# A change to a kernel

A Trainium2 kernel in raw Bass. Each change is traced through the code before it is run; then its result is given, and at the end why.

## The inputs

From the reference program:

~~~python
D_MODEL = 1024
BATCH = 1
SEQ = 256
DEPTH = 2
D_MIX = D_MODEL
MLSTM_HEADS = 4
MLSTM_DQK = D_MODEL // 8
MLSTM_DV = D_MODEL // 8
MLSTM_WIDTH = MLSTM_HEADS * MLSTM_DV
CONV_WIDTH = D_MIX - MLSTM_WIDTH
CONV_K = 3
CHUNK = 64
N_GROUPS = 4
EXPERTS_PER_GROUP = 4
TOP_K = 2
D_EXPERT = D_MODEL // 2
ALPHA = (2 * DEPTH) ** 0.25
BETA = (8 * DEPTH) ** -0.25
LN_EPS = 1e-5
IN_SIZES = (MLSTM_HEADS * MLSTM_DQK, MLSTM_HEADS * MLSTM_DQK, MLSTM_WIDTH, MLSTM_WIDTH,
            MLSTM_HEADS, MLSTM_HEADS, CONV_WIDTH, CONV_WIDTH, CONV_WIDTH)
D_IN = sum(IN_SIZES)
kernel_name = 'hybrid_mlstm_shortconv_hiermoe_deepnorm_adaln'
_drawn_inputs = setup_inputs
def setup_inputs(seed: int = 0) -> dict:
    key = jax.random.key(seed)
    ks = jax.random.split(key, 24)
    nrm = jax.random.normal
    H = MLSTM_HEADS
    G, E, F = N_GROUPS, EXPERTS_PER_GROUP, D_EXPERT
    x = nrm(ks[0], (BATCH, SEQ, D_MODEL), jnp.float32)
    c = nrm(ks[1], (BATCH, D_MODEL), jnp.float32)
    w_ada = nrm(ks[2], (DEPTH, D_MODEL, 6 * D_MODEL)) * (0.2 * D_MODEL ** -0.5)
    b_ada = 0.02 * nrm(ks[3], (DEPTH, 6 * D_MODEL))
    w_in = nrm(ks[4], (DEPTH, D_MODEL, D_IN)) * D_MODEL ** -0.5
    b_i = 0.1 * nrm(ks[5], (DEPTH, H))
    b_f = jnp.linspace(3.0, 6.0, H)[None, :] + 0.1 * nrm(ks[6], (DEPTH, H))
    b_gates = jnp.concatenate([b_i, b_f], axis=-1)
    mh_norm_w = 1.0 + 0.02 * nrm(ks[7], (DEPTH, MLSTM_WIDTH))
    w_conv = nrm(ks[8], (DEPTH, CONV_K, CONV_WIDTH)) * CONV_K ** -0.5
    w_out = nrm(ks[9], (DEPTH, D_MIX, D_MODEL)) * (BETA * D_MIX ** -0.5)
    ln1_g = 1.0 + 0.02 * nrm(ks[10], (DEPTH, D_MODEL))
    ln1_b = 0.02 * nrm(ks[11], (DEPTH, D_MODEL))
    w_grp = nrm(ks[12], (DEPTH, D_MODEL, G)) * D_MODEL ** -0.5
    b_grp = 0.01 * nrm(ks[13], (DEPTH, G))
    w_router = nrm(ks[14], (DEPTH, D_MODEL, G * E)) * D_MODEL ** -0.5
    b_router = 0.01 * nrm(ks[15], (DEPTH, G * E))
    w_gate = nrm(ks[16], (DEPTH, G, E, D_MODEL, F)) * D_MODEL ** -0.5
    w_up = nrm(ks[17], (DEPTH, G, E, D_MODEL, F)) * D_MODEL ** -0.5
    w_down = nrm(ks[18], (DEPTH, G, E, F, D_MODEL)) * (BETA * F ** -0.5)
    ln2_g = 1.0 + 0.02 * nrm(ks[19], (DEPTH, D_MODEL))
    ln2_b = 0.02 * nrm(ks[20], (DEPTH, D_MODEL))
    return {'x': x, 'c': c, 'w_ada': w_ada, 'b_ada': b_ada, 'w_in': w_in, 'b_gates': b_gates,
            'mh_norm_w': mh_norm_w, 'w_conv': w_conv, 'w_out': w_out, 'ln1_g': ln1_g,
            'ln1_b': ln1_b, 'w_grp': w_grp, 'b_grp': b_grp, 'w_router': w_router,
            'b_router': b_router, 'w_gate': w_gate, 'w_up': w_up, 'w_down': w_down,
            'ln2_g': ln2_g, 'ln2_b': ln2_b}
def setup_inputs(seed=0):
    import zlib
    import numpy as np
    out = dict(_drawn_inputs(seed))
    spreads = {}
    factors = {'mh_norm_w': 8.0, 'b_grp': 23.018, 'b_router': 20.486}
    for name, (base, spread) in spreads.items():
        noise = np.random.default_rng([zlib.crc32(name.encode()), seed]).standard_normal(out[name].shape)
        drawn = base * np.exp(spread * noise) if base else spread * noise
        out[name] = jnp.asarray(drawn.astype(out[name].dtype))
    for name, factor in factors.items():
        out[name] = (out[name] * factor).astype(out[name].dtype)
    return out
~~~

## The kernel

This version passes the check below. Parts that the changes do not touch are left out, as marked.

~~~python
from contextlib import ExitStack
import concourse.bass as bass
from concourse import mybir
ACT = mybir.ActivationFunctionType
ALU = mybir.AluOpType
AX = mybir.AxisListType
F32 = mybir.dt.float32
BF16 = mybir.dt.bfloat16
I32 = mybir.dt.int32
P = 128
HEADS = 4
EPS = 1e-5
CAP = 64
MASKED = -1e30
def trunk_kernel(nc, x, c, w_ada, b_ada, w_in, b_gates, mh_norm_w, w_conv, w_out, ln1_g, ln1_b,
                 w_grp, b_grp, w_router, b_router, w_gate, w_up, w_down, ln2_g, ln2_b, out):
    _, SEQ, D = x.shape
    DEPTH = w_in.shape[0]
    G, E, _, F = w_gate.shape[1:]
    T = SEQ // P
    KC = D // P
    FC = F // P
    DK = D // 8
    WM = HEADS * DK
    CH = WM // P
    EXPERTS = G * E
    PAIRS = EXPERTS // 2
# ... lines 28 to 32 left out
    RING = 6
    COLS = 512
    ADA1, PROJ, ADA2, WOUT, ADA3, MOE = 0, 4, 11, 15, 17, 21
# ... lines 36 to 43 left out
    with ctx:
# ... lines 45 to 48 left out
        bank = [ctx.enter_context(nc.psum_tensor(f"bank{i}", [P, COLS], F32)) for i in range(8)]
        ring = [sb(f"ring{i}", [P, KC, COLS]) for i in range(RING)]
        w_gates_sb = sb("w_gates_sb", [P, DEPTH, KC, 8])
        w_route_sb = sb("w_route_sb", [P, DEPTH, KC, G + EXPERTS])
        ident = sb("ident", [P, P])
        causal = sb("causal", [P, 3 * P])
        before = sb("before", [P, P])
# ... lines 56 to 65 left out
        b_route_col = sb("b_route_col", [G + EXPERTS, DEPTH])
# ... lines 67 to 73 left out
        mod = sb("mod", [P, 4, KC])
        part = sb("part", [P, 2, COLS])
        X = sb("X", [P, T, D])
        uT = sb("uT", [P, KC, SEQ])
        qT = sb("qT", [P, HEADS, SEQ])
# ... lines 79 to 87 left out
        hb = sb("hb", [P, T, WM])
# ... lines 89 to 107 left out
        tmp = sb("tmp", [P, COLS])
        logT = sb("logT", [G + EXPERTS, SEQ])
        logit = sb("logit", [P, T, G + EXPERTS])
        gmax = sb("gmax", [P, T, 1])
        grp1 = sb("grp1", [P, T, G])
        ew = sb("ew", [P, T, G, E])
# ... lines 114 to 121 left out
        dif = sb("dif", [P, T, G + 1])
        dexp = sb("dexp", [P, T, G + 1])
        wsum = sb("wsum", [P, T, 3])
        both = sb("both", [P, T, E])
        wboth = sb("wboth", [P, T, E])
        comb = sb("comb", [P, T, EXPERTS])
        mask = sb("mask", [P, T, EXPERTS])
        pos = sb("pos", [P, T, EXPERTS])
        pmax = sb("pmax", [P, 1])
        pall = sb("pall", [1, 1])
# ... lines 132 to 142 stand in the diff
        cols_landed = sem("cols_landed")
        small_landed = [sem(f"small_landed{l}") for l in range(DEPTH)]
        route_landed = sem("route_landed")
# ... lines 146 to 166 left out
        class ExpertSems:
            def __init__(self, tag):
# ... lines 169 to 171 left out
                self.xg_act = sem(f"xg_act{tag}")
                self.xg_dve = sem(f"xg_dve{tag}")
                self.gate = sem(f"gate_done{tag}")
                self.up = sem(f"up_done{tag}")
# ... lines 176 to 180 left out
                self.cTc = sem(f"combineT_copied{tag}")
                self.down = sem(f"down_done{tag}")
                self.dn_act = sem(f"down_act{tag}")
                self.dn_dve = sem(f"down_dve{tag}")
                self.added = sem(f"pair_added{tag}")
        main = ExpertSems("")
        over = [ExpertSems(f"_over{l}") for l in range(DEPTH)]
        over_landed = [[sem(f"over_landed{l}_{j}") for j in range(6)] for l in range(DEPTH)]
# ... lines 189 to 199 left out
        def slot(l, u):
            return (l * UNITS + u) % RING
        def arrived(eng, l, u, more=0):
            eng.wait_ge(landed[slot(l, u)], 16 * ((l * UNITS + u) // RING + 1) + 16 * more)
        def blocks_before(u):
            return [4, 8, 10, 12, 16, 20, 24][u]
        def released(eng, l, u):
            if u in ADA_UNIT:
                eng.wait_ge(ada_sum, 12 * l + ADA_UNIT.index(u) + 1)
            elif u < ADA2:
                eng.wait_ge(proj_done, NBLK * l + blocks_before(u - PROJ))
            elif u < MOE:
                eng.wait_ge(mix_done, 4 * l + 2 * (u - WOUT) + 2)
            else:
                pair, j = divmod(u - MOE, 6)
                expert_released(eng, PAIRS * l + pair, j)
        def expert_released(eng, n, j):
            if j < 4:
                eng.wait_ge((main.gate, main.up)[j // 2], 2 * n + j % 2 + 1)
            else:
                eng.wait_ge(main.down, 3 * n + 2 * (j % 2) + 1)
        def expert_dma(eng, l, p, j, s, signal):
            first = l * EXPERTS + 2 * p
            both = slice(first, first + 2) if isinstance(first, int) else bass.ds(first, 2)
            src = (wg_all, wu_all, wd_all)[j // 2][:, both, j % 2, :]
            dst = ring[s][:, :, :].rearrange("p (e r) n -> p e (r n)", e=2)
            eng.dma_start(dst, src).then_inc(signal, 16)
        def rows_of(c):
            return slice(c // 4 * COLS + c % 4, (c // 4 + 1) * COLS, 4)
        def load_gates(eng, l):
            eng.dma_start(b_gates_col[:, l:l + 1], b_gates[l].rearrange("(k a) -> k a", a=1)).then_inc(small_landed[l], 16)
            eng.dma_start(w_gates_sb[:, l, :, :], w_in[l].rearrange("(k p) n -> p k n", p=P)[:, :, COL_GATES:COL_GATES + 8]).then_inc(small_landed[l], 16)
        block = ctx.enter_context(nc.Block())
        @block.sync
        def _(sp):
            sp.dma_start(c_rows, c.rearrange("a (k p) -> (a k) p", p=P)).then_inc(c_landed, 16)
            for l in range(DEPTH):
                sp.dma_start(b_ada_rows[:, l, :], b_ada[l].rearrange("(k p) -> k p", p=P)).then_inc(cols_landed, 16)
                sp.dma_start(w_conv_rows[:, l, :], w_conv[l].rearrange("k (c p) -> (k c) p", p=P)).then_inc(cols_landed, 16)
                sp.dma_start(b_moe_rows[:, l, :], b_ada[l, 3 * D:5 * D].rearrange("(r n) -> r n", n=COLS)).then_inc(cols_landed, 16)
            for l in range(DEPTH):
                for u in range(MOE):
                    if l == 0 and u == PROJ:
                        for t in range(T):
                            sp.dma_start(X[:, t, :], x[0, t * P:(t + 1) * P, :]).then_inc(x_landed, 16)
                    if l * UNITS + u >= RING:
# ... lines 246 to 257 stand in the diff
                with sp.If(more != 0):
                    sp.wait_ge(main.down, 3 * PAIRS * (l + 1))
                    with sp.Fori(0, ROUNDS - 1) as r:
                        with sp.Fori(0, PAIRS) as p:
                            for j in range(6):
                                sp.wait_ge(over[l].down, 3 * (r * PAIRS + p))
                                expert_dma(sp, l, p, j, slot(l, MOE + j), over_landed[l][j])
                    sp.wait_ge(over[l].down, 3 * (ROUNDS - 1) * PAIRS)
            for t in range(T):
                sp.wait_ge(x_ready, 2 * T * (DEPTH - 1) + T + t + 1)
                sp.dma_start(out[0, t * P:(t + 1) * P, :], X[:, t, :]).then_inc(stored, 16)
            sp.wait_ge(stored, 16 * T)
        @block.gpsimd
        def _(pool):
# ... lines 272 to 274 left out
            def load_rows(l, which):
                g, b = ((ln1_g, ln1_b), (ln2_g, ln2_b))[which]
                gt = (2, 5)[which]
                pool.dma_start(gate_row[:, which, :], b_ada[l, gt * D:(gt + 1) * D].partition_broadcast(P)).then_inc(rows_landed, 16)
                pool.dma_start(ln_g[:, which, :], g[l].partition_broadcast(P)).then_inc(rows_landed, 16)
# ... lines 280 to 285 stand in the diff
            pool.memset(before[:, :], 1.0).then_inc(const_step, 1)
            pool.memset(ones[:, :], 1.0).then_inc(const_step, 1)
            pool.memset(pick_i[:, :], 0.0).then_inc(const_step, 1)
# ... lines 289 to 304 left out
            pool.iota(slots[:, :], pattern=[[1, CAP]], base=0, channel_multiplier=0,
                      allow_small_or_imprecise_dtypes=True).then_inc(const_step, 1)
            pool.iota(prefer[:, :], pattern=[[-1, G]], base=G, channel_multiplier=0,
# ... lines 308 to 310 left out
            for l in range(DEPTH):
                if l:
                    pool.wait_ge(x_ready, 2 * T * l)
# ... lines 314 to 319 stand in the diff
                n = 12 * l + i
                if i >= 2:
                    pe.wait_ge(ada_part, n - 1)
                arrived(pe, l, ADA_UNIT[i])
                w = ring[slot(l, ADA_UNIT[i])]
                for kc in range(KC):
# ... lines 326 to 329 left out
            def ada_extract(l, i):
# ... lines 331 to 333 left out
                else:
                    for q in range(4):
                        cols = slice(q, COLS, 4) if i >= 4 else slice(q * P, (q + 1) * P)
# ... lines 337 to 339 left out
            def ada_units(l, first, n):
                for i in range(first, first + n):
                    ada_unit(l, i)
                    if i > first:
                        ada_extract(l, i - 1)
                ada_extract(l, first + n - 1)
            def transpose_x(ready, value, step, cols):
                for t in range(T):
                    pe.wait_ge(ready, value + t * step)
                    for kc in range(KC):
# ... lines 350 to 359 left out
            def proj_channels(l, u, b0):
                arrived(pe, l, PROJ + u)
                w = ring[slot(l, PROJ + u)]
                for q in range(4):
                    wait_block(l, b0 + q)
                    for kc in range(KC):
                        last = pe.matmul(bank[4 + (b0 + q) % 4][:, 0:SEQ], w[:, kc, q * P:(q + 1) * P],
                                         uT[:, kc, :], start=(kc == 0), stop=(kc == KC - 1))
                    last.then_inc(proj_done, 1)
            def proj_tokens(l, u, b0):
                arrived(pe, l, PROJ + u)
                w = ring[slot(l, PROJ + u)]
                for t in range(T):
                    wait_block(l, b0 + t)
                    for kc in range(KC):
                        last = pe.matmul(bank[4 + (b0 + t) % 4][:, :], uT[:, kc, t * P:(t + 1) * P],
                                         w[:, kc, :], start=(kc == 0), stop=(kc == KC - 1))
# ... lines 377 to 382 stand in the diff
                                         X[:, t, rows_of(kc)], disp[b][:, t, :],
# ... lines 384 to 395 stand in the diff
            def hidden_T(S, n):
                pe.wait_ge(S.hh, n + 1)
                for f in range(FC):
                    last = pe.transpose(bank[6][:, f * P:(f + 1) * P], hh[:, f // 2 * SEQ + f % 2:(f // 2 + 1) * SEQ:2],
                                        ident[:, :])
                last.then_inc(S.hT, 1)
            def combine_T(S, n, b):
                pe.wait_ge(S.dispw, n + 1)
                for t in range(T):
                    last = pe.transpose(bank[7][:, t * P:(t + 1) * P], dispw[b][:, t, :], ident[:, :])
                last.then_inc(S.cT, 1)
            def down(S, n, s, here):
                def part_of(h, half):
                    for i in range(2):
                        f = 2 * h + i
                        for j in range(2):
                            last = pe.matmul(bank[6 + half][CAP * j:CAP * (j + 1), :], hhT[:, f, CAP * j:CAP * (j + 1)],
                                             ring[s[h]][:, 4 * j + 2 * i + half, :],
                                             start=(f == 0), stop=(f == FC - 1), tile_position=(0, CAP * j))
                    return last
                pe.wait_ge(S.hTc, n + 1)
                here(0)
                part_of(0, 0)
                pe.wait_ge(S.cTc, n + 1)
                part_of(0, 1).then_inc(S.down, 1)
# ... lines 421 to 455 stand in the diff
            pe.wait_ge(cols_landed, 16 * 3 * DEPTH)
            for i in range(DEPTH):
                pe.transpose(bank[7][:, 64 * i:64 * i + NMOD], b_ada_rows[:, i, :], ident[0:NMOD, 0:NMOD])
# ... lines 459 to 464 left out
            for l in range(DEPTH):
# ... lines 466 to 473 left out
                for kc in range(KC):
                    last = pe.matmul(bank[3][0:8, 0:SEQ], w_gates_sb[:, l, kc, :], uT[:, kc, :],
                                     start=(kc == 0), stop=(kc == KC - 1))
# ... lines 477 to 522 left out
                for half in range(2):
                    arrived(pe, l, WOUT + half)
                    w = ring[slot(l, WOUT + half)]
                    for t in range(T):
                        for kc in range(KC):
                            last = pe.matmul(bank[2 * t + half][:, :], mixT[:, kc, t * P:(t + 1) * P], w[:, kc, :],
                                             start=(kc == 0), stop=(kc == KC - 1))
# ... lines 530 to 534 left out
                pe.wait_ge(route_landed, 16 * 6 * DEPTH)
                for kc in range(KC):
                    last = pe.matmul(bank[6][0:G + EXPERTS, 0:SEQ], w_route_sb[:, l, kc, :], uT[:, kc, :],
                                     start=(kc == 0), stop=(kc == KC - 1))
                last.then_inc(logT_done, 1)
                for b in range(4):
                    pe.matmul(bank[b][:, :], zeros[:, 0:P], zeros[:, :], start=True, stop=False, skip_group_check=True)
                pe.wait_ge(logT_copied, l + 1)
                for t in range(T):
                    last = pe.transpose(bank[6][:, 32 * t:32 * t + G + EXPERTS], logT[:, t * P:(t + 1) * P],
                                        ident[0:G + EXPERTS, 0:G + EXPERTS])
# ... lines 546 to 549 left out
                pe.matmul(bank[6][:, 0:EXPERTS], before[:, :], mask[:, 0, :], start=True, stop=True)
                pe.matmul(bank[6][:, EXPERTS:2 * EXPERTS], ones[:, :], mask[:, 0, :], start=True, stop=False)
                pe.matmul(bank[6][:, EXPERTS:2 * EXPERTS], before[:, :], mask[:, 1, :],
                          start=False, stop=True).then_inc(pos_done, 1)
                ada_extract(l, GATE2)
                ada_extract(l, GATE2 + 1)
                gather(main, PAIRS * l, 0)
# ... lines 557 to 568 stand in the diff
                    s = [slot(l, MOE + j) for j in range(6)]
                    with pe.Fori(0, ROUNDS - 1) as r:
                        with pe.Fori(0, PAIRS) as p:
                            n = r * PAIRS + p
                            gather(S, n, 0)
# ... lines 574 to 585 stand in the diff
        def _(act):
            steps = [0]
            def link(ins):
                steps[0] += 1
                ins.then_inc(act_step, 1)
                act.wait_ge(act_step, steps[0])
            def ada_copies(l, first, n):
                for i in range(first, first + n):
# ... lines 594 to 597 left out
            def modulate(l, which):
                for kc in (2, 3, 6, 7):
                    act.wait_ge(xT_ready, 8 * l + 4 * which + kc // 2 + 1)
                    act.activation(uT[:, kc, :], bank[kc // 2][:, (kc % 2) * SEQ:(kc % 2 + 1) * SEQ], ACT.Identity,
                                   bias=mod[:, 2 * which, kc:kc + 1], scale=mod[:, 2 * which + 1, kc:kc + 1]).then_inc(uT_act, 1)
            def rsqrt(first, n, ready, value, done):
                act.wait_ge(ready, value)
                link(act.activation(lnv[:, first:first + n], var[:, first:first + n], ACT.Ln))
# ... lines 606 to 615 stand in the diff
                act.wait_ge(S.gate, 2 * n + 2)
                act.wait_ge(S.hh, n)
                act.activation(sg, bank[4][:, :], ACT.Silu).then_inc(S.sg, 1)
            def copies(S, n):
                act.wait_ge(S.hT, n + 1)
                act.activation(hb[:, 0, :], bank[6][:, :], ACT.Copy).then_inc(S.hTc, 1)
                act.wait_ge(S.down, 3 * n + 2)
                act.activation(dn[:, 0:COLS], bank[6][:, :], ACT.Copy).then_inc(S.dn_act, 1)
            load_gates(act, 0)
            act.wait_ge(cT_ready, 1)
            for kc in range(KC):
                last = act.activation(cond[:, kc, :], bank[6][:, 256 + kc:257 + kc].to_broadcast([P, 32]), ACT.Silu)
            last.then_inc(cond_ready, 1)
# ... lines 629 to 645 stand in the diff
                link(act.activation(gate_ln, gate_neg, ACT.Exp))
                act.activation(gate_ln, gate_ln, ACT.Ln, bias=1.0).then_inc(ln_ready, 1)
                for b in range(8):
                    act.wait_ge(proj_done, NBLK * l + b + 1)
                    act.activation((qT, kT)[b // 4][:, b % 4, :], bank[4 + b % 4][:, 0:SEQ], ACT.Copy).then_inc(proj_act, 1)
# ... lines 651 to 677 left out
                ada_copies(l, 9, 1)
                act.wait_ge(mod_ready, 2 * l + 2)
                modulate(l, 1)
# ... lines 681 to 703 stand in the diff
                    if l + 1 < DEPTH:
                        ada_copies(l + 1, t, 1)
                    ln_rsqrt(l, 1, t)
        @block.vector
        def _(dve):
# ... lines 709 to 713 left out
            def modulate(l, which):
                for kc in (0, 1, 4, 5):
                    dve.wait_ge(xT_ready, 8 * l + 4 * which + kc // 2 + 1)
                    dve.tensor_scalar(uT[:, kc, :], bank[kc // 2][:, (kc % 2) * SEQ:(kc % 2 + 1) * SEQ],
                                      mod[:, 2 * which + 1, kc:kc + 1], mod[:, 2 * which, kc:kc + 1],
                                      ALU.mult, ALU.add).then_inc(uT_dve, 1)
            def newton(first, n, ready, value):
                dve.wait_ge(ready, value)
                link(dve.tensor_tensor(nt[:, first:first + n], rstd[:, first:first + n], rstd[:, first:first + n], ALU.mult))
                link(dve.tensor_tensor(nt[:, first:first + n], nt[:, first:first + n], var[:, first:first + n], ALU.mult))
                link(dve.tensor_scalar(nt[:, first:first + n], nt[:, first:first + n], -0.5, 1.5, ALU.mult, ALU.add))
                link(dve.tensor_tensor(rstd[:, first:first + n], rstd[:, first:first + n], nt[:, first:first + n], ALU.mult))
            def gate_rows(l, which, i0):
                for half in range(2):
                    dve.wait_ge(ada_ext, 12 * l + i0 + half + 1)
                    cols = slice(half * COLS, (half + 1) * COLS)
                    dve.scalar_tensor_tensor(out=gate_row[:, which, cols], in0=bank[4 + half][:, :], scalar=1.0,
                                             in1=gate_row[:, which, cols], op0=ALU.add, op1=ALU.add).then_inc(gate_row_ready, 1)
            def shift_scale(l):
                dve.wait_ge(ada_ext, 12 * l + 10)
                dve.tensor_tensor(mod[:, 2, :], bank[6][:, 2 * KC:3 * KC], b_ada_col[:, l, 3 * KC:4 * KC], ALU.add)
                dve.scalar_tensor_tensor(out=mod[:, 3, :], in0=bank[6][:, 4 * KC:5 * KC], scalar=1.0,
                                         in1=b_ada_col[:, l, 4 * KC:5 * KC], op0=ALU.add, op1=ALU.add).then_inc(mod_ready, 1)
            def residual_norm(l, which, between=None):
                def add(t, half):
                    if which == 0:
                        dve.wait_ge(mix_done, 4 * l + 2 * half + t + 1)
                    elif half == 0 and t == 0:
                        dve.wait_ge(y_done, l + 1)
                    cols = slice(half * COLS, (half + 1) * COLS)
                    link(dve.tensor_tensor(tmp[:, :], bank[2 * t + half][:, :], gate_row[:, which, cols], ALU.mult))
                    link(dve.scalar_tensor_tensor(out=X[:, t, cols], in0=X[:, t, cols], scalar=ALPHA,
                                                  in1=tmp[:, :], op0=ALU.mult, op1=ALU.add))
                    link(dve.bn_stats(stats[:, t, half, :], X[:, t, cols]))
                def moments(t):
                    link(dve.bn_aggr(mv[:, t, :], stats[:, t, :, :].rearrange("p a b -> p (a b)")))
                    dve.tensor_scalar(var[:, t:t + 1], mv[:, t, 1:2], EPS, None, ALU.add).then_inc(var_ready, 1)
                def centre(t):
                    link(dve.scalar_tensor_tensor(out=X[:, t, :], in0=X[:, t, :], scalar=mv[:, t, 0:1],
                                                  in1=ln_g[:, which, :], op0=ALU.subtract, op1=ALU.mult))
                def finish(t):
                    newton(t, 1, rs_ready, T * (2 * l + which) + t + 1)
                    dve.scalar_tensor_tensor(out=X[:, t, :], in0=X[:, t, :], scalar=rstd[:, t:t + 1],
                                             in1=ln_b[:, which, :], op0=ALU.mult, op1=ALU.add).then_inc(x_ready, 1)
                add(0, 0)
                if which == 0:
# ... lines 760 to 774 stand in the diff
                    between()
                    dve.wait_ge(mod_ready, 2 * l + 2)
            def first_of(value, biggest, chosen):
# ... lines 778 to 781 left out
            def halves(e0):
                for j in range(2):
                    e = e0 + j
                    yield slice(CAP * j, CAP * (j + 1)), slice(e, e + 1) if isinstance(e, int) else bass.ds(e, 1)
            def build_disp(S, e0, b):
                for half, e in halves(e0):
                    for t in range(T):
                        last = dve.tensor_scalar(disp[b][:, t, half], slots[:, :], pos[:, t, e], None, ALU.is_equal)
                last.then_inc(S.disp, 1)
            def build_dispw(S, e0, b):
                for half, e in halves(e0):
                    for t in range(T):
                        last = dve.tensor_scalar(dispw[b][:, t, half], slots[:, :], pos[:, t, e], comb[:, t, e],
                                                 ALU.is_equal, ALU.mult)
                last.then_inc(S.dispw, 1)
# ... lines 797 to 806 stand in the diff
                dve.wait_ge(S.sg, n + 1)
# ... lines 808 to 816 stand in the diff
            dve.memset(zeros[:, :], 0.0)
            dve.memset(v_ext[:, :, :, DK:DK + 1], 1.0)
            dve.memset(zT[:, :, 0:2], 0.0)
# ... lines 820 to 825 left out
            for l in range(DEPTH):
                if l == 0:
                    dve.wait_ge(cols_ready, 1)
                    for i in range(DEPTH):
                        dve.tensor_copy(b_ada_col[:, i, 0:3 * KC], bank[7][:, 64 * i:64 * i + 3 * KC])
                        dve.tensor_copy(b_ada_col[:, i, 3 * KC:5 * KC].rearrange("p (r k) -> p r k", k=4),
# ... lines 832 to 836 left out
                dve.tensor_tensor(mod[:, 0, :], bank[6][:, 0:KC], b_ada_col[:, l, 0:KC], ALU.add)
                last = dve.scalar_tensor_tensor(out=mod[:, 1, :], in0=bank[6][:, KC:2 * KC], scalar=1.0,
                                                in1=b_ada_col[:, l, KC:2 * KC], op0=ALU.add, op1=ALU.add)
# ... lines 840 to 844 left out
                link(dve.tensor_scalar(gate_pre, bank[3][0:8, 0:SEQ], b_gates_col[:, l:l + 1], None, ALU.add))
# ... lines 846 to 868 left out
                for h in range(HEADS):
# ... lines 870 to 872 left out
                    dve.scalar_tensor_tensor(out=expo[:, h, SEQ:SEQ + P], in0=g[:, P:SEQ], scalar=a_col[:, 1, h:h + 1],
                                             in1=causal[:, SEQ:SEQ + P], op0=ALU.add, op1=ALU.add).then_inc(arg_ready, 1)
# ... lines 875 to 903 left out
                dve.tensor_scalar(var[:, :], mv_h[:, :, 1], EPS, None, ALU.add).then_inc(hvar_ready, 1)
# ... lines 905 to 917 left out
                dve.tensor_tensor(hb[:, :, :], hb[:, :, :], o_sig[:, :, :], ALU.mult).then_inc(h_ready, 1)
# ... lines 919 to 933 left out
                dve.wait_ge(route_landed, 16 * 6 * DEPTH)
                dve.tensor_scalar(logT[:, :], bank[6][0:G + EXPERTS, 0:SEQ], b_route_col[:, l:l + 1], None,
                                  ALU.add).then_inc(logT_copied, 1)
# ... lines 937 to 944 left out
                link(dve.tensor_reduce(sel[:, :, :], ew[:, :, :, :].rearrange("p t g e -> p t e g"), AX.X, ALU.add))
                link(dve.tensor_reduce(m1[:, :, :], sel[:, :, :], AX.X, ALU.max))
                first_of(sel[:, :, :], m1[:, :, :], top1[:, :, :])
                link(dve.scalar_tensor_tensor(out=sel2[:, :, :], in0=top1[:, :, :], scalar=MASKED, in1=sel[:, :, :],
                                              op0=ALU.mult, op1=ALU.add))
                link(dve.tensor_reduce(m2[:, :, :], sel2[:, :, :], AX.X, ALU.max))
                dve.tensor_tensor(dif[:, :, G:G + 1], m2[:, :, :], m1[:, :, :], ALU.subtract).then_inc(dif_ready, 1)
                first_of(sel2[:, :, :], m2[:, :, :], top2[:, :, :])
                link(dve.tensor_tensor(both[:, :, :], top1[:, :, :], top2[:, :, :], ALU.add))
                dve.tensor_tensor(mask[:, :, :].rearrange("p t (g e) -> p t g e", g=G),
                                  both[:, :, :].unsqueeze(2).to_broadcast([P, T, G, E]),
                                  grp1[:, :, :].unsqueeze(3).to_broadcast([P, T, G, E]), ALU.mult).then_inc(mask_ready, 1)
                dve.wait_ge(pos_done, l + 1)
                link(dve.scalar_tensor_tensor(out=pos[:, :, :], in0=bank[6][:, 0:2 * EXPERTS].rearrange("p (t e) -> p t e", t=T),
                                              scalar=1.0, in1=mask[:, :, :], op0=ALU.add, op1=ALU.mult))
                link(dve.tensor_scalar(pos[:, :, :], pos[:, :, :], -1.0, None, ALU.add))
                dve.tensor_reduce(pmax[:, :], pos[:, :, :].rearrange("p t e -> p (t e)"), AX.X, ALU.max).then_inc(pmax_ready, 1)
                build_disp(main, 0, 0)
                gate_rows(l, 1, GATE2)
                dve.wait_ge(dexp_ready, l + 1)
                dve.tensor_reduce(wsum[:, :, 0:1], dexp[:, :, 0:G], AX.X, ALU.add)
                link(dve.tensor_scalar(wsum[:, :, 1:2], dexp[:, :, G:G + 1], 1.0, None, ALU.add))
                link(dve.tensor_tensor(wsum[:, :, 0:1], wsum[:, :, 0:1], wsum[:, :, 1:2], ALU.mult))
                link(dve.reciprocal(wsum[:, :, 0:1], wsum[:, :, 0:1]))
                link(dve.tensor_tensor(wboth[:, :, :], top2[:, :, :], dexp[:, :, G:G + 1].to_broadcast([P, T, E]), ALU.mult))
                link(dve.tensor_tensor(wboth[:, :, :], wboth[:, :, :], top1[:, :, :], ALU.add))
                link(dve.tensor_tensor(wboth[:, :, :], wboth[:, :, :], wsum[:, :, 0:1].to_broadcast([P, T, E]), ALU.mult))
                link(dve.tensor_tensor(comb[:, :, :].rearrange("p t (g e) -> p t g e", g=G),
# ... lines 973 to 999 stand in the diff
                    with dve.Fori(0, ROUNDS - 1) as r:
                        dve.wait_ge(S.disp, r * PAIRS)
                        dve.tensor_scalar(pos[:, :, :], pos[:, :, :], -float(CAP), None, ALU.add).then_inc(S.added, 1)
                        dve.wait_ge(S.added, (r + 1) * (PAIRS + 1) - PAIRS)
                        dve.memset(scm[:, :, :], 0.0)
                        with dve.Fori(0, PAIRS) as p:
# ... lines 1006 to 1014 stand in the diff
_INS = ['x', 'c', 'w_ada', 'b_ada', 'w_in', 'b_gates', 'mh_norm_w', 'w_conv', 'w_out', 'ln1_g', 'ln1_b',
        'w_grp', 'b_grp', 'w_router', 'b_router', 'w_gate', 'w_up', 'w_down', 'ln2_g', 'ln2_b']
def kernel(**inputs):
# ... lines 1018 to 1031 left out
~~~

## The check

Each version is built for the chip and then run in the instruction-level simulator with its race detector on. The run must end, and the outputs must be finite and agree with the reference within bounds. A version can fail by a data race, a semaphore race, a deadlock, NaN or inf, wrong values, a read of memory that it has not written, or a refusal by the build. The simulator fills memory that was never written with NaN and refuses most reads of bytes that still belong to an earlier tile. The race detector takes semaphore waits and drains, with what follows from them, as order. Queue order serves between TensorE's matmuls and transposes, except in the row-tile case below; on another engine it does not order a compute instruction's write after an earlier compute instruction's read, whatever the distance. It also counts as data races, when nothing orders them, two engines on one PSUM bank and 32-partition quadrant, reads included; two matmuls from different row tiles of one tiling mode into one bank and quadrant; and two Pool instructions in which different Q7 cores both read or both write the same 16 partitions, the cores being counted from each operand's start partition. A wait on an engine's compute instruction covers its earlier compute instructions. Most reads of SBUF or PSUM bytes last written under another tensor's name are refused, padding included.

## Change 1, to the kernel above

~~~diff
--- before.py
+++ after.py
@@ -132,11 +132,12 @@
         flag = sb("flag", [1, DEPTH], I32)
         disp = [ccT[:, i, :].rearrange("p (t s) -> p t s", t=T) for i in range(2)]
         dispw = [ccT[:, 2 + i, :].rearrange("p (t s) -> p t s", t=T) for i in range(2)]
-        xg = qT[:, :, :].rearrange("p h s -> p (h s)").rearrange("p (k s) -> p k s", k=KC)
+        xg = [buf.rearrange("p h s -> p (h s)").rearrange("p (k s) -> p k s", k=KC)
+              for buf in (qT[:, :, :], uT[:, 0:4, :])]
         dn = kT[:, :, :].rearrange("p h s -> p (h s)")
         sg, hh = o_sig[:, 0, :], o_sig[:, 1, :]
         hhT = hb[:, 0, :].rearrange("p (f s) -> p f s", f=FC)
-        combT = hb[:, 1, 0:SEQ]
+        combT = [hb[:, 1, i * SEQ:(i + 1) * SEQ] for i in range(2)]
         landed = [sem(f"landed{i}") for i in range(RING)]
         x_landed = sem("x_landed")
         c_landed = sem("c_landed")
@@ -246,12 +247,9 @@
                         prev = (l, u - RING) if u >= RING else (l - 1, UNITS + u - RING)
                         released(sp, *prev)
                     sp.dma_start(ring[slot(l, u)][:, :, :], unit_source(l, u)).then_inc(landed[slot(l, u)], 16)
-                for j in range(6):
-                    released(sp, l, MOE + j - RING)
-                    expert_dma(sp, l, 0, j, slot(l, MOE + j), landed[slot(l, MOE + j)])
-                with sp.Fori(1, PAIRS) as p:
+                for p in range(PAIRS):
                     for j in range(6):
-                        expert_released(sp, PAIRS * l + p - 1, j)
+                        released(sp, l, MOE + 6 * p + j - RING)
                         expert_dma(sp, l, p, j, slot(l, MOE + j), landed[slot(l, MOE + j)])
                 sp.wait_ge(flag_ready, l + 1)
                 more = sp.value_load(flag[0:1, l:l + 1])
@@ -280,6 +278,14 @@
                 pool.dma_start(ln_b[:, which, :], b[l].partition_broadcast(P)).then_inc(rows_landed, 16)
                 if which == 0:
                     pool.dma_start(mh_w[:, :], mh_norm_w[l].partition_broadcast(P)).then_inc(rows_landed, 16)
+            def load_route(i):
+                pool.dma_start(b_route_col[0:G, i:i + 1], b_grp[i].rearrange("(k a) -> k a", a=1)).then_inc(route_landed, 16)
+                pool.dma_start(b_route_col[G:G + EXPERTS, i:i + 1], b_router[i].rearrange("(k a) -> k a", a=1)).then_inc(route_landed, 16)
+                for h in range(2):
+                    pool.dma_start(w_route_sb[:, i, 4 * h:4 * h + 4, 0:G],
+                                   w_grp[i].rearrange("(h p j) n -> p h j n", p=P, j=4)[:, h, :, :]).then_inc(route_landed, 16)
+                    pool.dma_start(w_route_sb[:, i, 4 * h:4 * h + 4, G:G + EXPERTS],
+                                   w_router[i].rearrange("(h p j) n -> p h j n", p=P, j=4)[:, h, :, :]).then_inc(route_landed, 16)
             pool.memset(ident[:, :], 0.0).then_inc(const_step, 1)
             pool.memset(partials[:, :], 0.0).then_inc(const_step, 1)
             pool.memset(causal[:, :], 0.0).then_inc(const_step, 1)
@@ -314,6 +320,11 @@
                 arrived(pool, l, PROJ + 1)
                 load_rows(l, 0)
                 load_rows(l, 1)
+                if l == 0:
+                    for i in range(DEPTH):
+                        load_route(i)
+                    for i in range(1, DEPTH):
+                        load_gates(pool, i)
         @block.tensor
         def _(pe):
             def ada_unit(l, i):
@@ -377,6 +388,9 @@
                     last.then_inc(proj_done, 1)
             def gather(S, n, b):
                 pe.wait_ge(S.disp, n + 1)
+                if S is main and n % PAIRS:
+                    pe.wait_ge(S.dn_act, n - 1)
+                    pe.wait_ge(S.dn_dve, n - 1)
                 for kc in range(KC):
                     for t in range(T):
                         last = pe.matmul(bank[6 + kc // 4][:, (kc % 4) * P:(kc % 4 + 1) * P],
@@ -384,12 +398,12 @@
                                          start=(t == 0), stop=(t == T - 1))
                     if kc % 4 == 3:
                         last.then_inc(S.gath, 1)
-            def gate_up(bk, s, here, done):
+            def gate_up(bk, b, s, here, done):
                 for h in range(2):
                     here(h)
                     for k in range(4):
                         for j in range(2):
-                            last = pe.matmul(bank[bk][CAP * j:CAP * (j + 1), :], xg[:, 4 * h + k, CAP * j:CAP * (j + 1)],
+                            last = pe.matmul(bank[bk][CAP * j:CAP * (j + 1), :], xg[b][:, 4 * h + k, CAP * j:CAP * (j + 1)],
                                              ring[s[h]][:, 4 * j + k, :], start=(h == 0 and k == 0),
                                              stop=(h == 1 and k == 3), tile_position=(0, CAP * j))
                     last.then_inc(done, 1)
@@ -421,35 +435,39 @@
                 here(1)
                 part_of(1, 0).then_inc(S.down, 1)
                 part_of(1, 1).then_inc(S.down, 1)
-            def combine(S, n):
-                pe.wait_ge(S.cTc, n + 1)
-                for half in range(2):
-                    pe.wait_ge((S.dn_act, S.dn_dve)[half], n + 1)
-                    for t in range(T):
-                        last = pe.matmul(bank[2 * t + half][:, :], combT[:, t * P:(t + 1) * P],
-                                         dn[:, half * COLS:(half + 1) * COLS], start=False, stop=False,
-                                         skip_group_check=True)
-                last.then_inc(S.added, 1)
-            def pair(l, p, b, first=False, final=False):
-                n = PAIRS * l + p
-                turn = p
+            def combine(S, n, b, half):
+                if half == 0:
+                    pe.wait_ge(S.cTc, n + 1)
+                pe.wait_ge((S.dn_act, S.dn_dve)[half], n + 1)
+                for t in range(T):
+                    last = pe.matmul(bank[2 * t + half][:, :], combT[b][:, t * P:(t + 1) * P],
+                                     dn[:, half * COLS:(half + 1) * COLS], start=False, stop=False,
+                                     skip_group_check=True)
+                if half:
+                    last.then_inc(S.added, 1)
+            def pair(l, p):
+                n, b = PAIRS * l + p, p % 2
                 s = [slot(l, MOE + j) for j in range(6)]
                 pe.wait_ge(main.xg_act, n + 1)
                 pe.wait_ge(main.xg_dve, n + 1)
-                gate_up(4, s[0:2], lambda i: arrived(pe, l, MOE + i, turn), main.gate)
-                if first:
+                gate_up(4, b, s[0:2], lambda i: arrived(pe, l, MOE + i, p), main.gate)
+                if p + 1 < PAIRS:
+                    gather(main, n + 1, 1 - b)
+                if p == 0:
                     pe.wait_ge(flag_ready, l + 1)
+                gate_up(5, b, s[2:4], lambda i: arrived(pe, l, MOE + 2 + i, p), main.up)
+                if p:
+                    combine(main, n - 1, 1 - b, 0)
+                if p + 1 < PAIRS:
+                    pe.wait_ge(main.xg_act, n + 2)
+                    pe.wait_ge(main.xg_dve, n + 2)
                 else:
-                    combine(main, n - 1)
-                gate_up(5, s[2:4], lambda i: arrived(pe, l, MOE + 2 + i, turn), main.up)
-                if not final:
-                    gather(main, n + 1, 1 - b)
-                    pe.wait_ge(main.xg_act, n + 2)
+                    pe.wait_ge(main.dn_dve, n)
+                combine_T(main, n, b)
                 hidden_T(main, n)
-                if not final:
-                    pe.wait_ge(main.xg_dve, n + 2)
-                combine_T(main, n, b)
-                down(main, n, s[4:6], lambda i: arrived(pe, l, MOE + 4 + i, turn))
+                if p:
+                    combine(main, n - 1, 1 - b, 1)
+                down(main, n, s[4:6], lambda i: arrived(pe, l, MOE + 4 + i, p))
             pe.wait_ge(consts, 1)
             pe.wait_ge(c_landed, 16)
             pe.transpose(bank[6][:, 256:256 + KC], c_rows, ident[0:KC, 0:KC]).then_inc(cT_ready, 1)
@@ -557,12 +575,10 @@
                 pe.wait_ge(gate_row_ready, 4 * l + 4)
                 pe.wait_ge(pmax_ready, l + 1)
                 pe.transpose(bank[5][0:1, 0:P], pmax[:, :], ident[:, :]).then_inc(pmaxT_done, 1)
-                pair(l, 0, 0, first=True)
-                with pe.Fori(0, (PAIRS - 2) // 2) as i:
-                    pair(l, 2 * i + 1, 1)
-                    pair(l, 2 * i + 2, 0)
-                pair(l, PAIRS - 1, 1, final=True)
-                combine(main, PAIRS * (l + 1) - 1)
+                for p in range(PAIRS):
+                    pair(l, p)
+                for half in range(2):
+                    combine(main, PAIRS * (l + 1) - 1, (PAIRS - 1) % 2, half)
                 more = pe.value_load(flag[0:1, l:l + 1])
                 with pe.If(more != 0):
                     S = over[l]
@@ -574,12 +590,13 @@
                             pe.wait_ge(S.xg_act, n + 1)
                             pe.wait_ge(S.xg_dve, n + 1)
                             here = lambda j: pe.wait_ge(over_landed[l][j], 16 * n + 16)
-                            gate_up(4, s[0:2], lambda i: here(i), S.gate)
-                            gate_up(5, s[2:4], lambda i: here(2 + i), S.up)
+                            gate_up(4, 0, s[0:2], lambda i: here(i), S.gate)
+                            gate_up(5, 0, s[2:4], lambda i: here(2 + i), S.up)
                             hidden_T(S, n)
                             combine_T(S, n, 0)
                             down(S, n, s[4:6], lambda i: here(4 + i))
-                            combine(S, n)
+                            combine(S, n, 0, 0)
+                            combine(S, n, 0, 1)
                 pe.matmul(bank[0][:, :], zeros[:, 0:P], zeros[:, :], start=False, stop=True,
                           skip_group_check=True).then_inc(y_done, 1)
         @block.scalar
@@ -606,10 +623,10 @@
                 act.activation(rstd[:, first:first + n], lnv[:, first:first + n], ACT.Exp, scale=-0.5).then_inc(done, 1)
             def ln_rsqrt(l, which, t):
                 rsqrt(t, 1, var_ready, T * (2 * l + which) + t + 1, rs_ready)
-            def xg_half(S, n):
+            def xg_half(S, n, b):
                 act.wait_ge(S.gath, 2 * n + 1)
                 for kc in range(4):
-                    last = act.activation(xg[:, kc, :], bank[6][:, kc * P:(kc + 1) * P], ACT.Identity,
+                    last = act.activation(xg[b][:, kc, :], bank[6][:, kc * P:(kc + 1) * P], ACT.Identity,
                                           bias=mod[:, 2, kc:kc + 1], scale=mod[:, 3, kc:kc + 1])
                 last.then_inc(S.xg_act, 1)
             def silu(S, n):
@@ -629,17 +646,6 @@
             for l in range(DEPTH):
                 done = T if l else 0
                 ada_copies(l, done, 4 - done)
-                if l == 0:
-                    for i in range(1, DEPTH):
-                        load_gates(act, i)
-                    for i in range(DEPTH):
-                        act.dma_start(b_route_col[0:G, i:i + 1], b_grp[i].rearrange("(k a) -> k a", a=1)).then_inc(route_landed, 16)
-                        act.dma_start(b_route_col[G:G + EXPERTS, i:i + 1], b_router[i].rearrange("(k a) -> k a", a=1)).then_inc(route_landed, 16)
-                        for h in range(2):
-                            act.dma_start(w_route_sb[:, i, 4 * h:4 * h + 4, 0:G],
-                                          w_grp[i].rearrange("(h p j) n -> p h j n", p=P, j=4)[:, h, :, :]).then_inc(route_landed, 16)
-                            act.dma_start(w_route_sb[:, i, 4 * h:4 * h + 4, G:G + EXPERTS],
-                                          w_router[i].rearrange("(h p j) n -> p h j n", p=P, j=4)[:, h, :, :]).then_inc(route_landed, 16)
                 act.wait_ge(mod_ready, 2 * l + 1)
                 modulate(l, 0)
                 act.wait_ge(neg_ready, l + 1)
@@ -681,23 +687,19 @@
                 act.wait_ge(dif_ready, l + 1)
                 act.activation(dexp[:, :, :], dif[:, :, :], ACT.Exp).then_inc(dexp_ready, 1)
                 ada_copies(l, GATE2, 2)
-                xg_half(main, PAIRS * l)
-                def pair(p, final=False):
+                xg_half(main, PAIRS * l, 0)
+                for p in range(PAIRS):
                     n = PAIRS * l + p
                     silu(main, n)
-                    if not final:
-                        xg_half(main, n + 1)
+                    if p + 1 < PAIRS:
+                        xg_half(main, n + 1, (p + 1) % 2)
                     copies(main, n)
-                pair(0)
-                with act.Fori(0, PAIRS - 2) as p:
-                    pair(p + 1)
-                pair(PAIRS - 1, final=True)
                 act.wait_ge(flag_ready, l + 1)
                 more = act.value_load(flag[0:1, l:l + 1])
                 with act.If(more != 0):
                     with act.Fori(0, ROUNDS - 1) as r:
                         with act.Fori(0, PAIRS) as p:
-                            xg_half(over[l], r * PAIRS + p)
+                            xg_half(over[l], r * PAIRS + p, 0)
                             silu(over[l], r * PAIRS + p)
                             copies(over[l], r * PAIRS + p)
                 for t in range(T):
@@ -760,15 +762,15 @@
                     add(1, 0)
                 add(0, 1)
                 moments(0)
+                centre(0)
                 if which == 0:
-                    centre(0)
+                    finish(0)
+                    add(1, 1)
                 else:
                     add(1, 0)
-                add(1, 1)
+                    finish(0)
+                    add(1, 1)
                 moments(1)
-                if which == 1:
-                    centre(0)
-                finish(0)
                 centre(1)
                 finish(1)
                 if between:
@@ -797,10 +799,10 @@
             def build(S, e0, b):
                 build_disp(S, e0, b)
                 build_dispw(S, e0, b)
-            def xg_half(S, n):
+            def xg_half(S, n, b):
                 dve.wait_ge(S.gath, 2 * n + 2)
                 for kc in range(4, KC):
-                    last = dve.tensor_scalar(xg[:, kc, :], bank[7][:, (kc - 4) * P:(kc - 3) * P], mod[:, 3, kc:kc + 1],
+                    last = dve.tensor_scalar(xg[b][:, kc, :], bank[7][:, (kc - 4) * P:(kc - 3) * P], mod[:, 3, kc:kc + 1],
                                              mod[:, 2, kc:kc + 1], ALU.mult, ALU.add)
                 last.then_inc(S.xg_dve, 1)
             def hidden(S, n):
@@ -808,9 +810,9 @@
                 dve.wait_ge(S.up, 2 * n + 2)
                 dve.wait_ge(S.hT, n)
                 dve.tensor_tensor(hh, sg, bank[5][:, :], ALU.mult).then_inc(S.hh, 1)
-            def combine_copy(S, n):
+            def combine_copy(S, n, b):
                 dve.wait_ge(S.cT, n + 1)
-                dve.tensor_copy(combT, bank[7][:, 0:SEQ]).then_inc(S.cTc, 1)
+                dve.tensor_copy(combT[b], bank[7][:, 0:SEQ]).then_inc(S.cTc, 1)
             def down_copy(S, n):
                 dve.wait_ge(S.down, 3 * n + 3)
                 dve.tensor_copy(dn[:, COLS:2 * COLS], bank[7][:, :]).then_inc(S.dn_dve, 1)
@@ -973,27 +975,20 @@
                                        wboth[:, :, :].unsqueeze(2).to_broadcast([P, T, G, E]),
                                        grp1[:, :, :].unsqueeze(3).to_broadcast([P, T, G, E]), ALU.mult))
                 build_dispw(main, 0, 0)
-                xg_half(main, PAIRS * l)
+                xg_half(main, PAIRS * l, 0)
                 dve.wait_ge(pmaxT_done, l + 1)
                 link(dve.tensor_reduce(pall[:, :], bank[5][0:1, 0:P], AX.X, ALU.max))
                 dve.tensor_scalar(flag[:, l:l + 1], pall[:, :], float(CAP), None, ALU.is_ge).then_inc(flag_ready, 1)
                 build(main, 2, 1)
-                def pair(p, b, more=True, final=False):
-                    n = PAIRS * l + p
+                for p in range(PAIRS):
+                    n, b = PAIRS * l + p, p % 2
+                    if p + 1 < PAIRS:
+                        xg_half(main, n + 1, 1 - b)
                     hidden(main, n)
-                    if not final:
-                        xg_half(main, n + 1)
-                    combine_copy(main, n)
-                    if more:
+                    combine_copy(main, n, b)
+                    if p + 2 < PAIRS:
                         build(main, 2 * p + 4, b)
                     down_copy(main, n)
-                pair(0, 0)
-                with dve.Fori(0, (PAIRS - 4) // 2) as i:
-                    pair(2 * i + 1, 1)
-                    pair(2 * i + 2, 0)
-                pair(PAIRS - 3, 1)
-                pair(PAIRS - 2, 0, more=False)
-                pair(PAIRS - 1, 1, more=False, final=True)
                 more = dve.value_load(flag[0:1, l:l + 1])
                 with dve.If(more != 0):
                     S = over[l]
@@ -1006,9 +1001,9 @@
                             n = r * PAIRS + p
                             dve.wait_ge(S.cT, n)
                             build(S, 2 * p, 0)
-                            xg_half(S, n)
+                            xg_half(S, n, 0)
                             hidden(S, n)
-                            combine_copy(S, n)
+                            combine_copy(S, n, 0)
                             down_copy(S, n)
                         dve.wait_ge(S.added, (r + 1) * (PAIRS + 1))
                 residual_norm(l, 1)
~~~

### Trace

1. Hunks in order.
   - `xg` becomes two buffers, qT and `uT[:, 0:4, :]`. `combT` becomes two 256-column slices of `hb[:, 1, :]`.
   - SP: the pair loop is unrolled and uses `released`.
   - Pool takes over the route loads and the layer-1 gate loads.
   - PE: `gather` waits on `dn_act`/`dn_dve`; `combine` is split by half; `pair` is reordered over banks 4 to 7 and unrolled.
   - DVE: `finish(0)` moves before `add(1, 1)`, `xg_half` moves before `hidden`, and the pairs are unrolled.

2. Shapes. `uT[:, 0:4, :]` has 4*256 = 1024 columns, which is KC=8 times 128. `combT[1]` is hb row 1, columns 256:512, and WM is 512. Both fit. Each byte is written and read under uT or hb, so no tensor name changes.

3. SP. For p=0, `released(sp, l, MOE + j - RING)` gives u = 15..20 as before. For p=1, j=0, u=21, so divmod(0,6) names pair 0, j 0. For p=7, j=5, u=62, naming pair 6, j 5. Slots stay `slot(l, MOE + j)`. PE's `arrived(..., p)` asks 16 more per pair, one per DMA. The release values 2n+1, 2n+2 (gate, up) and 3n+1, 3n+3 (down) still mark the last use of each half. The counts agree.

4. Pool loads. `load_route` issues 2 + 2*2 = 6 DMAs per layer; the waits ask `16 * 6 * DEPTH` = 192, which matches. `load_gates(pool, 1)` gives 32 on `small_landed[1]`, as ACT's did. All are issued at l=0, before Pool's wait on `x_ready`, so layer 0 routing cannot be blocked by it. There is no transpose, so SWDGE is legal. The largest has 128*8 short runs spread over the engines.

5. Could PE `gather(main, n+1, 1-b)` overwrite banks 6 and 7 while they are read? Before it, pair n waited `xg_act` and `xg_dve` n+1, and the new waits ask dn_act and dn_dve >= n, meaning pair n-1's copies. At n=0 the call is gather(1), value 0, and no down has run. At n=1, value 1. At n=6, value 6. At a layer start n=8, gather(9) waits 8. All readers are covered.

6. After the gather, `gate_up(5, b, ...)` needs bank 5 free. For p=0 `flag_ready` covers DVE's read of the pmax row; for p>0 `hidden_T(n-1)` waited hh >= n. `combine_T` writes bank 7 after `xg_dve` n+2, and `hidden_T` writes bank 6 after `xg_act` n+2. For p=7 the explicit `dn_dve` n and combine's `dn_act` n serve. `down` then waits hTc and cTc before writing banks 6 and 7. No bank conflict remains.

7. Buffer reuse.
   - `xg_half(n+1)` writes xg[1-b]; its last readers are pair n-1's two gate_up calls, earlier than the gather that raises `gath`. uT's routing matmuls are likewise earlier. The next modulate starts from `xT_ready`, raised by PE after it waited for both xg writers.
   - combT[b] is overwritten after cT n+1. Its reader combine(n-2) finished both halves before `down(n-1)`, while combine(n-1) half 1 reads the other slice.
   - dn half 0 is rewritten after down 3n+2 and half 1 after 3n+3, both after combine(n-1).
   - disp[b] is rebuilt after gath of n and of n+1; dispw[b] after `combine_copy` waited cT n+1.

8. Deadlock in the pair order? PE needs dn n for the gather, which ACT and DVE finished in pair n-1. ACT: silu needs gate 2n+2 and hh n; xg needs gath. DVE: xg needs gath, hidden needs sg and up 2n+2, neither of which PE delays for hidden. PE then awaits hh n+1, and after cT and hT awaits the copies. Builds supply disp p+3 per trip: 2+6 = 8 per layer. For p=7 no gather is awaited by any engine. The chain moves.

9. Overflow branch. Both halves of combine still give one `added` per pair, so the (r+1)*(PAIRS+1) waits keep their count. It uses xg[0], combT[0] and disp[0], all last touched by pair 6 and released through PE. The final main combine uses index 7%2 = 1, and n-1 elsewhere uses 1-b. The parity is right.

10. `residual_norm`. `finish(0)` now increments `x_ready` before `add(1, 1)` reads bank[3]. `modulate` shows that the x transposes land in banks 0 to 3, so could PE overwrite bank 3 for t=0 too early? `x_ready` alone no longer covers that read. For which=1, ACT runs `ada_copies(l + 1, t, 1)` then `ln_rsqrt(l, 1, t)`. Copies 2 and 3 of the next layer (`ada_copies(l, done, 4 - done)`) come after ACT's wait on `var_ready` for t=1, which `moments(1)` raises after `add(1, 1)` through `link`. If PE extracts those units before transposing x, bank 3 is protected. For which=0, `ada_copies(l, 9, 1)` stands late on ACT and would give the same chain if the t=1 rsqrt precedes it. PE's call sites and that ACT stretch are left out, so this order is not settled by printed lines.

11. Cycle in that reorder? DVE in finish(0) awaits rs_ready for t=0, needing only var_ready from moments(0), already issued. For which=1, ACT's ada copies 0 and 1 need PE units that follow `y_done`, not x. `nt`, `rstd` and `var` are split by t, and add(1,1) touches X[:, 1], not X[:, 0]. The centre result is linked before finish. Arithmetic order per t is unchanged.

12. DVE's `value_load` of flag follows `hidden` waits on `up`, which PE raised after `flag_ready`. The write is visible.

13. Weighing: the pair pipeline, counts and aliases close. The riskiest access is `add(1, 1)` on bank[3] after the early `x_ready`; the likely closing line is ACT's `var_ready` wait in `ln_rsqrt` ahead of the remaining `ada_copies`, which PE consumes. A pass is the better forecast, with a bank 3 data race as the leading alternative.

Verdict before the run: it passes the check (chance of passing: 70 in 100).

### Result

The version passed the check.

## Why change 1 passed

A near version failed with a data race:

~~~text
PsumBankConflict: PSUM bank conflict (core 0): PE WRITE(bank7) and the earlier DVE READ(bank7) both use PSUM bank 7, partitions 0-31, and nothing orders them: the earlier instruction is DVE instruction #316 and engine PE is only synchronized with DVE instructions through #315.
Prior Instruction I-4455 : DVE TensorCopy wait:S[down_done]>=21 out=[dt.float32@kT_set+512:[[1024, 128], [1, 512]]] in=[dt.float32@bank7_set:[[512, 128], [1, 512]]]  update:S[down_dve]++1
[cut]
~~~

From that version to this one:

~~~diff
--- before.py
+++ after.py
@@ -462,4 +462,6 @@
                     pe.wait_ge(main.xg_act, n + 2)
                     pe.wait_ge(main.xg_dve, n + 2)
+                else:
+                    pe.wait_ge(main.dn_dve, n)
                 combine_T(main, n, b)
                 hidden_T(main, n)
~~~

Likely the easiest break was the last pair of a layer. `combine_T` writes bank 7, and `down_copy` of the previous pair reads it. The change moves `combine_T` ahead of `hidden_T`, and so ahead of its `S.hh` wait. It also moves the `dn_dve` wait of `combine` half 1 behind both.

For p < 7, `pe.wait_ge(main.xg_dve, n + 2)` closes this. DVE issues `xg_half(main, n + 1, 1 - b)` after `down_copy(main, n - 1)`, and a wait on an engine's compute instruction covers its earlier compute instructions. At p = 7 there is no such half, so `pe.wait_ge(main.dn_dve, n)` does the work. In layer 0, n = 7 asks for all copies of pairs 0 to 6.

The near version lacks exactly that `else`. Its message names a DVE copy out of bank 7 waiting `down_done` >= 21. From 3n + 3 = 21, that is `down_copy` of pair 6. The PE write is cut off; it is likely the `combine_T` of pair 7.

The old kernel was covered, since `combine(main, n - 1)` waited `dn_dve` before bank 5 was filled.

The deciding rule is the check's: two engines on one bank and quadrant need an order. The Trainium skill's PSUM page calls such a meeting a hardware error. The near version on a chip: not run.

The trace in hindsight. Step 6 decided it: "For p=7 the explicit `dn_dve` n and combine's `dn_act` n serve" names the line whose absence failed the near version. Step 13 nevertheless ranked the bank 3 read of `add(1, 1)` as riskiest.



Step 10 rests on left-out PE call sites and a left-out ACT stretch. The pass settles that doubt for the detector: the early `x_ready` leaves no unordered access on bank 3, though which wait does it is not printed. Step 11 on the `ada` units after `y_done` and step 7 on `xT_ready` also rest on left-out lines; the run ended without a deadlock or a reported race.

To carry over. When PSUM writes are moved ahead of waits in a software-pipelined loop, check the last trip separately: a wait that protected a bank through the next trip's work is missing there, and unless another wait or a barrier already orders the write after the previous reader, it needs a wait for that reader.
